# A change to a kernel

A Trainium2 kernel in Tile for eight cores. Each change is traced through the code before it is run; then its result is given, and at the end why.

## The inputs

From the reference program:

~~~python
D_MODEL = 1024
BATCH = 1
SEQ = 256
DEPTH = 1
CHUNK = 64
N_META = 16
POOL_WIDTH = 512
POOL_WINDOWS = (2, 4, 8, 16)
POOL_GROUPS = len(POOL_WINDOWS)
POOL_GROUP_DIM = POOL_WIDTH // POOL_GROUPS
POOL_OUT_DIM = D_MODEL // POOL_GROUPS
CONV_WIDTH = 512
CONV_KERNEL = 31
N_BRANCHES = 2
IN_COLS = POOL_WIDTH + 2 * CONV_WIDTH + N_BRANCHES * D_MODEL
N_EXPERTS = 32
TOP_K = 4
D_EXPERT = D_MODEL
SWIGLU_LIMIT = 7.0
SWIGLU_ALPHA = 1.702
MOE_BLOCK = 256
RMS_EPS = 1e-5
LN_EPS = 1e-5
kernel_name = "hybrid_pool_conformerconv_moe_block"
_drawn_inputs = setup_float32
def setup_float32(seed: int = 0) -> dict:
    key = jax.random.key(0)
    ks = jax.random.split(key, 24)
    f32 = jnp.float32
    n = lambda k, s, sc: jax.random.normal(k, s, f32) * sc
    L_ = DEPTH
    return {
        "x": n(ks[0], (BATCH, SEQ, D_MODEL), 1.0),
        "meta_tokens": n(ks[1], (N_META, D_MODEL), 1.0),
        "norm_mix_g": 1.0 + n(ks[2], (L_, D_MODEL), 0.05),
        "w_in": n(ks[3], (L_, D_MODEL, IN_COLS), D_MODEL ** -0.5),
        "b_in": n(ks[4], (L_, IN_COLS), 0.02),
        "w_pool_grp": n(ks[5], (L_, POOL_GROUPS, POOL_GROUP_DIM, POOL_OUT_DIM), POOL_GROUP_DIM ** -0.5),
        "pool_scale": 1.0 + n(ks[6], (L_, D_MODEL), 0.1),
        "w_dwconv": n(ks[7], (L_, CONV_KERNEL, CONV_WIDTH), CONV_KERNEL ** -0.5),
        "b_dwconv": n(ks[8], (L_, CONV_WIDTH), 0.02),
        "conv_ln_g": 1.0 + n(ks[9], (L_, CONV_WIDTH), 0.05),
        "conv_ln_b": n(ks[10], (L_, CONV_WIDTH), 0.02),
        "w_pw2": n(ks[11], (L_, CONV_WIDTH, D_MODEL), CONV_WIDTH ** -0.5),
        "b_pw2": n(ks[12], (L_, D_MODEL), 0.02),
        "w_out": n(ks[13], (L_, D_MODEL, D_MODEL), D_MODEL ** -0.5),
        "norm_ffn_g": 1.0 + n(ks[14], (L_, D_MODEL), 0.05),
        "router_w": n(ks[15], (L_, D_MODEL, N_EXPERTS), D_MODEL ** -0.5),
        "router_b": n(ks[16], (L_, N_EXPERTS), 0.01),
        "w_gate_up": n(ks[17], (L_, N_EXPERTS, D_MODEL, 2 * D_EXPERT), D_MODEL ** -0.5),
        "b_gate_up": n(ks[18], (L_, N_EXPERTS, 2 * D_EXPERT), 0.02),
        "w_down": n(ks[19], (L_, N_EXPERTS, D_EXPERT, D_MODEL), D_EXPERT ** -0.5),
        "b_down": n(ks[20], (L_, N_EXPERTS, D_MODEL), 0.02),
        "norm_final_g": 1.0 + n(ks[21], (D_MODEL,), 0.05),
    }
def setup_float32(seed=0):
    import zlib
    import numpy as np
    out = dict(_drawn_inputs(seed))
    spreads = {}
    factors = {'b_gate_up': 5.768, 'b_down': 6.568}
    for name, (base, spread) in spreads.items():
        noise = np.random.default_rng([zlib.crc32(name.encode()), seed]).standard_normal(out[name].shape)
        drawn = base * np.exp(spread * noise) if base else spread * noise
        out[name] = __import__('jax').numpy.asarray(drawn.astype(out[name].dtype))
    for name, factor in factors.items():
        out[name] = (out[name] * factor).astype(out[name].dtype)
    return out
def setup_inputs():
    return {k: jnp.asarray(v).astype(jnp.bfloat16) for k, v in setup_float32(0).items()}
~~~

## The kernel

This version passes the check below. Parts that the changes do not touch are left out, as marked.

~~~python
import concourse.bass as bass
from concourse import mybir
from concourse.libnrt import PhysicalAddress, get_dma_mask_from_physical, logical_to_physical_core_id
BF = mybir.dt.bfloat16
F32 = mybir.dt.float32
HF = mybir.dt.float16
ALU = mybir.AluOpType
ACT = mybir.ActivationFunctionType
AX = mybir.AxisListType
C8 = ("core_a", "core_b", "hbm")
RG = [list(range(8))]
D = 1024
NM = 16
L = 272
NE = 4
CAP = 64
EPS = 1e-5
def input_shard_spec():
    return {
        "w_pool_grp": (None, ("core_a", "core_b"), None, "hbm"),
        "pool_scale": (None, C8),
        "w_dwconv": (None, None, C8),
# ... lines 23 to 31 left out
def kernel(tc, ins, outs):
    nc = tc.nc
    out = outs[0]
    def sync_dep(later, earlier, why):
        tc.add_manual_dep(
            later.ins, earlier.ins.name,
            mybir.DependencyInfo(mybir.DependencyClass.Sync, mybir.DependencyReason.DATA),
            reason=why)
    def after(later, earlier):
        tc.add_manual_dep(
            later.ins, earlier.ins.name,
            mybir.DependencyInfo(mybir.DependencyClass.NoSync, mybir.DependencyReason.DATA),
            reason="issue order")
    def later(engine, first):
        class Later:
            def __getattr__(self, name):
                def call(*args, **kw):
                    i_ = getattr(engine, name)(*args, **kw)
                    after(i_, first)
                    return i_
                return call
        return Later()
    import contextlib
    with contextlib.ExitStack() as st:
        cst = st.enter_context(tc.tile_pool(name="cst", bufs=1))
        wp = st.enter_context(tc.tile_pool(name="wp", bufs=2))
        wpc = st.enter_context(tc.tile_pool(name="wpc", bufs=1))
        est = contextlib.ExitStack()
        sb = est.enter_context(tc.tile_pool(name="sb", bufs=1))
        c_all = cst.tile([128, 8, 128], HF, name="c_all")
        mixed_r = sb.tile([128, 256], HF, name="mixed_r")
        recv1 = cst.tile([128, 1024], HF, name="recv1")
        gates = sb.tile([128, 3, 256], HF, name="gates")
        pool_r = sb.tile([64, 256], HF, name="pool_r")
        hn_all = cst.tile([128, 8, 256], HF, name="hn_all")
        g_all = cst.tile([128, 2, 32], F32, name="g_all")
        recv2 = cst.tile([128, 2048], HF, name="recv2")
        o_all = cst.tile([128, 8, 131], F32, name="o_all")
        ones = cst.tile([128, 128], BF, name="ones")
        nc.vector.memset(ones[:], 1.0)
        ident = cst.tile([128, 128], BF, name="ident")
        nc.gpsimd.affine_select(ident[:], ones[:], pattern=[[-1, 128]], base=0, channel_multiplier=1,
                                compare_op=ALU.is_equal, fill=0.0)
        identh = cst.tile([128, 128], HF, name="identh")
        nc.vector.tensor_copy(identh[:], ident[:])
        tri = cst.tile([128, 128], BF, name="tri")
        nc.gpsimd.affine_select(tri[:], ones[:], pattern=[[1, 128]], base=0, channel_multiplier=-1,
                                compare_op=ALU.is_gt, fill=0.0)
        iota1 = cst.tile([128, CAP], F32, name="iota1")
        nc.gpsimd.iota(iota1[:], pattern=[[1, CAP]], base=1, channel_multiplier=0,
                       allow_small_or_imprecise_dtypes=True)
        nhalf = cst.tile([128, 4], F32, name="nhalf")
        nc.vector.memset(nhalf[:], -0.5)
        eps1 = cst.tile([128, 1], F32, name="eps1")
        nc.vector.memset(eps1[:], EPS)
        warm = cst.tile([128, 4], F32, name="warm")
# ... lines 88 to 90 left out
        gu_t, dn_t = [], []
        AHEAD = 12
        sent = []
        def paced(n, **kw):
            i_ = nc.sync.dma_start(**kw)
            at = sent[-1][1] if sent else 0
            done = [j for j, end in sent if end <= at - AHEAD]
            if done:
                sync_dep(i_, done[-1], "pace")
            sent.append((i_, at + n))
        def load_gu(e, pool, ks=range(8)):
            if len(gu_t) == e:
                gu_t.append([])
            for k in ks:
                if k % 2 == 0:
                    t_ = pool.tile([128, 2, 2048], BF, name=f"gu{k}", tag=f"gu{k}")
                    gu_t[e] += [t_[:, 0], t_[:, 1]]
                for h in (slice(0, 1024), slice(1024, 2048)) if e or k else (slice(0, 2048),):
                    paced(4 if e or k else 8, out=gu_t[e][k][:, h], in_=wgu[0, e, k * 128:(k + 1) * 128, h])
        def load_dn(e, pool, pairs=False):
            d_l = []
            for k in range(4):
                if pairs:
                    if k % 2 == 0:
                        t2 = pool.tile([128, 2, 2, 1024], BF, name=f"dnp{k // 2}", tag=f"dnp{k // 2}")
                    t_ = t2[:, k % 2]
                else:
                    t_ = pool.tile([128, 2048], BF, name=f"dn{k}", tag=f"dn{k}")
# ... lines 119 to 123 left out
                else:
                    src = wdn[0, e, :, k * 256:(k + 1) * 256].rearrange("(a p) n -> p a n", p=128)
                    for a, b in ((0, 4), (4, 7), (7, 8)) if k == 3 else ((0, 4), (4, 8)):
                        paced(b - a, out=t_[:, a:b], in_=src[:, a:b])
            dn_t.append(d_l)
        xt = [sb.tile([128, D], BF, name=f"x{i}") for i in range(2)]
        xm = sb.tile([NM, D], BF, name="xm", tag="xm")
        w_in = sb.tile([128, 8, 448], BF, name="w_in")
        wi = ins["w_in"][0].rearrange("(k p) n -> p k n", p=128)
        rows = sb.tile([64, 128], BF, name="rows")
        b5 = sb.tile([1, 448], BF, name="b5")
# ... lines 135 to 155 left out
        bdw = sb.tile([1, 64], BF, name="bdw")
        nc.gpsimd.dma_start(out=bdw[:], in_=ins["b_dwconv"][:, :])
        w_pool = sb.tile([64, 2, 128], BF, name="w_pool")
# ... lines 159 to 164 left out
        ident2 = sb.tile([128, 64], BF, name="ident2")
        nc.vector.tensor_tensor(ident2[:], ident[:, 0:64], ident[:, 64:128], op=ALU.add)
        vpid = nc.vector.partition_id()
        with tc.collective(replica_groups=RG, shared_outs=[c_all[:], gates[:], pool_r[:], mixed_r[:], recv1[:], hn_all[:], g_all[:], recv2[:], o_all[:]],
                           sems=15) as cc:
            s_c, s_r1, s_hn, s_g, s_f0, s_f2, s_f3, s_o0, s_o2, s_o3, s_ga, s_po, s_mx, s_f4, s_o4 = cc.sems
            with tc.psum_pool(name="psA", bufs=8) as pp:
                def bank(dt=F32):
                    n = 512 if dt == F32 else 1024
                    return pp.tile([128, n], dt, name="bank", tag="bank")
                pr_ps = bank(BF)
                nc.tensor.transpose(pr_ps[:, 0:64], rows[:], ident[0:64, 0:64])
                cols = cst.tile([128, 64], F32, name="cols")
# ... lines 178 to 180 left out
                onel = sb.tile([1, L], BF, name="onel")
                nc.vector.memset(onel[:], 1.0)
                ss = sb.tile([128, 3], F32, name="ss")
                nc.vector.memset(ss[:], 1.0)
                junk = sb.tile([128, D], BF, name="junk", tag="tA0")
                junk2 = sb.tile([128, D], BF, name="junk2", tag="tA1")
# ... lines 187 to 189 left out
                junk3 = sb.tile([NM, D], BF, name="junk3", tag="tC")
                nc.scalar.activation(junk3[:], xm[:], ACT.Square, accum_out=ss[0:NM, 2:3])
                rs = sb.tile([128, 3], F32, name="rs")
                nc.vector.tensor_scalar(rs[:], ss[:], 1.0 / D, EPS, op0=ALU.mult, op1=ALU.add)
                pow_i = nc.gpsimd.tensor_tensor(rs[:], rs[:], nhalf[:, 0:3], op=ALU.pow)
                wdiag = sb.tile([128, 16, 64], BF, name="wdiag")
# ... lines 196 to 199 left out
                def pool_dma(**kw):
                    after(nc.gpsimd.dma_start(**kw), wd_i)
                w_pw2 = sb.tile([128, 4, 128], BF, name="w_pw2")
                pool_dma(out=w_pw2[:], in_=ins["w_pw2"][0].rearrange("(p k) n -> p k n", k=4))
                lnr = sb.tile([1, 1024], BF, name="lnr")
                gfr = sb.tile([1, 1024], BF, name="gfr", tag="xm")
# ... lines 206 to 208 left out
                w_out = sb.tile([128, 2, 512], BF, name="w_out")
                pool_dma(out=w_out[:], in_=ins["w_out"][0].rearrange("(h p) n -> p h n", h=2))
                rw = sb.tile([128, 8, 32], BF, name="rw")
                pool_dma(out=rw[:], in_=ins["router_w"][0].rearrange("(p k) n -> p k n", k=8))
                rb = sb.tile([1, 32], BF, name="rb")
                pool_dma(out=rb[:], in_=ins["router_b"][:, :])
                bgu = cst.tile([9, NE, 2, 128], BF, name="bgu")
# ... lines 216 to 218 left out
                e8 = cst.tile([9, 8, 64], BF, name="e8")
                nc.vector.memset(e8[:], 1.0)
                xs = [sb.tile([128, D], HF, name=f"xs{i}", tag=f"tA{i}") for i in range(2)]
                xsm = sb.tile([NM, D], HF, name="xsm", tag="tC")
# ... lines 223 to 226 left out
                xT = sb.tile([128, 8, L], HF, name="xT", tag="tD")
# ... lines 228 to 237 left out
                def proj(c0, t0, n=128):
                    ps = bank()
                    nc.tensor.matmul(ps[0:n, 0:L - t0], b5[:, c0:c0 + n], onel[:, t0:L], start=True, stop=False)
                    for k in range(8):
                        nc.tensor.matmul(ps[0:n, 0:L - t0], w_in[:, k, c0:c0 + n], xT[:, k, t0:L],
                                         start=False, stop=k == 7)
                    return ps
                ps_vg = proj(64, 0)
                a2 = sb.tile([128, 288], HF, name="a2")
                nc.vector.memset(a2[:], 0.0)
                sg = sb.tile([128, L], F32, name="sg", tag="sg")
# ... lines 249 to 251 left out
                ptab = cst.tile([128, 8, 4], F32, name="ptab")
# ... lines 253 to 255 left out
                pcoef = cst.tile([128, 4], F32, name="pcoef")
                vpar = vpid % 2
                w_pool2 = sb.tile([64, 2, 128], BF, name="w_pool2")
# ... lines 259 to 267 left out
                c_sb = sb.tile([128, 128], HF, name="c_sb")
                nc.scalar.copy(c_sb[:], c_ps[:, 0:128])
                inc = cc.remote_dma_broadcast_einops(c_all[:], c_sb[:], remote_sem=s_c, repeat="R p f -> S p R f")
                cc.wait_inc(s_c, inc, acquire=[c_all[:]])
                e1 = cc.last_trigger
                for h in range(2):
                    nc.scalar.activation(gates[:, h, :], proj(192 + h * 128, NM)[:, 0:256], ACT.Sigmoid)
                u = sb.tile([64, L], F32, name="u", tag="u")
                nc.vector.tensor_copy(u[:], ps_u[0:64, 0:L])
                win = [u]
                for i, w in enumerate((1, 2, 4, 8)):
                    s_ = sb.tile([64, L], F32, name=f"win{i}", tag="win", bufs=3)
# ... lines 280 to 283 left out
                for g in range(4):
                    n_ = sb.tile([64, 256], HF if g == 3 else F32, name=f"dacc{g}", tag="dacc", bufs=2)
                    nc.vector.scalar_tensor_tensor(out=n_[:], in0=win[g + 1][:, NM:L], scalar=pcoef[0:64, g:g + 1],
                                                   in1=u[:, NM:L] if g == 0 else dacc[:], op0=ALU.mult,
                                                   op1=ALU.subtract if g == 0 else ALU.add)
                    dacc = n_
                def to_peer(*moves):
                    for arm in tc.SwitchCoreId([mybir.EngineType.Pool], n=128):
                        peer = logical_to_physical_core_id(arm.logical ^ 1, 0, trn_type="TRN2")
                        to = PhysicalAddress.from_phys(peer)
                        mask = get_dma_mask_from_physical(arm.pa.phys, peer)
                        assert mask == 0xffff
                        for dst, src, sem in moves:
                            cc.remote_dma(dst, src[arm.logical % 2], remote_sem=sem, pid=to.pnc, routing_id=to.rid,
                                          dma_engine_mask=mask)
                    for dst, src, sem in moves:
                        cc.wait_inc(sem, 16, acquire=[dst])
                to_peer((gates[:, 2, :], (gates[:, 1, :], gates[:, 0, :]), s_ga), (pool_r[:], [dacc[:]] * 2, s_po))
                def pool_dma1(**kw):
                    after(nc.gpsimd.dma_start(**kw), e1)
                bdn = cst.tile([NE, D], BF, name="bdn")
                pool_dma1(out=bdn[:], in_=ins["b_down"][0])
                gfin = sb.tile([4, 256], BF, name="gfin")
# ... lines 307 to 311 left out
                q4 = cst.tile([4, 4, 32], BF, name="q4")
# ... lines 313 to 316 left out
                q4t = cst.tile([4, 2, 4, 16], BF, name="q4t")
# ... lines 318 to 321 left out
                sel = cst.tile([128, 2, 32], HF, name="sel")
# ... lines 323 to 327 left out
                oddm = sb.tile([128, 2], F32, name="oddm")
                vector.tensor_reduce(out=oddm[:], in_=ident[:].rearrange("p (a h j) -> p h a j", a=4, h=2), axis=AX.XY, op=ALU.add)
                selh = sb.tile([128, 2, 2, 32], HF, name="selh")
                for h in range(2):
                    vector.tensor_scalar(selh[:, h], sel[:], oddm[:, h:h + 1], None, op0=ALU.mult)
                identf = cst.tile([128, 128], F32, name="identf")
                vector.tensor_copy(identf[:], ident[:])
                sel3 = cst.tile([128, 2, 2, 32], F32, name="sel3")
# ... lines 336 to 339 left out
                m4 = sb.tile([128, 128], F32, name="m4")
                id32 = sb.tile([128, 32], F32, name="id32")
# ... lines 342 to 344 left out
                selx = sb.tile([128, 2, 32], BF, name="selx")
# ... lines 346 to 348 left out
                rw32 = sb.tile([128, 8, 32], F32, name="rw32")
                rw_i = nc.gpsimd.tensor_copy(rw32[:], rw[:])
                after(rw_i, e1)
                w_out2 = sb.tile([128, 2, 512], BF, name="w_out2", tag="tD")
# ... lines 353 to 362 left out
                lnf = sb.tile([128, 16], F32, name="lnf")
                lnf_i = nc.scalar.copy(lnf[:], ln_ps[:, 0:16])
                after(nc.scalar.activation(warm[:], nhalf[:], ACT.Silu), lnf_i)
                st6 = sb.tile([128, 2, 6], F32, name="st6")
                mv = sb.tile([128, 2, 2], F32, name="mv")
                cn = sb.tile([128, 2, 512], HF, name="cn", tag="tA0")
                lrs = sb.tile([128, 2], F32, name="lrs")
                cview = c_all[:].rearrange("p r (t c) -> p t r c", t=2)
                ccop = sb.tile([128, 2, 512], HF, name="ccop", tag="tA1")
# ... lines 372 to 380 left out
                sl = sb.tile([128, 4, 256], HF, name="sl", tag="tC")
# ... lines 382 to 391 left out
                m1 = sb.tile([128, 256], F32, name="m1")
                nc.vector.scalar_tensor_tensor(out=m1[:].unsqueeze(1), in0=ya_ps[:, 0:256].unsqueeze(1), scalar=cols[:, 16:17],
                                               in1=gates[:, bass.ds(2 * vpar, 1), :], op0=ALU.mult, op1=ALU.mult)
                m2 = sb.tile([128, 256], F32, name="m2", tag="sg")
                nc.vector.scalar_tensor_tensor(out=m2[:].unsqueeze(1), in0=yb_ps[:, 0:256].unsqueeze(1), scalar=cols[:, 17:18],
                                               in1=gates[:, bass.ds(2 - vpar, 1), :], op0=ALU.add, op1=ALU.mult)
                mixed = sb.tile([128, 256], HF, name="mixed")
                nc.vector.tensor_tensor(mixed[:], m1[:], m2[:], op=ALU.add)
                to_peer((mixed_r[:], [mixed[:]] * 2, s_mx))
                part1 = sb.tile([128, 1024], HF, name="part1", tag="tC")
                pps = [bank(), bank()]
                for h, m_ in enumerate((mixed, mixed_r)):
                    for t in range(2):
                        nc.tensor.matmul(pps[t][:], m_[:, t * 128:(t + 1) * 128], w_out2[:, h, :], start=h == 0, stop=h == 1)
                nc.scalar.copy(part1[:, 0:512], pps[0][:])
                nc.vector.tensor_copy(part1[:, 512:1024], pps[1][:])
                inc = cc.remote_dma_broadcast_einops(recv1[:], part1[:], remote_sem=s_r1,
                                                     rearrange="R (S j) f -> S (R j) f")
                cc.wait_inc(s_r1, inc, acquire=[recv1[:]])
                gf_ps = bank()
                nc.tensor.matmul(gf_ps[:, 0:192], q4[:].rearrange("a b c -> a (b c)"), gfin[:, 0:192], start=True, stop=True)
                nc.tensor.matmul(gf_ps[:, 192:256], q4t[:].rearrange("a t b c -> a (t b c)"), gfin[:, 192:256], start=True,
                                 stop=True)
                gfb = cst.tile([128, 256], F32, name="gfb")
# ... lines 416 to 418 left out
                rbb = sb.tile([32, 32], F32, name="rbb")
# ... lines 420 to 443 left out
                hq = cst.tile([128, 256], F32, name="hq")
                nc.vector.tensor_copy(hq[:], hq_ps[:, 0:256])
                ssq = sb.tile([128, 1], F32, name="ssq")
                hjunk = sb.tile([128, 256], BF, name="hjunk")
                nc.scalar.activation(hjunk[:], hq_ps[:, 0:256], ACT.Square, accum_out=ssq[:])
                hgT = sb.tile([128, 8, 32], F32, name="hgT", tag="u")
# ... lines 450 to 453 left out
                hrs = sb.tile([128, 1], F32, name="hrs")
                nc.vector.tensor_scalar(hrs[:], sm_ps[:, 0:1], 1.0 / D, EPS, op0=ALU.mult, op1=ALU.add)
                nc.gpsimd.tensor_tensor(hrs[:], hrs[:], nhalf[:, 0:1], op=ALU.pow)
                hnq = sb.tile([128, 256], HF, name="hnq")
                nc.vector.tensor_scalar(hnq[:], hq[:], hrs[:], None, op0=ALU.mult)
                inc = cc.remote_dma_broadcast_einops(hn_all[:], hnq[:], remote_sem=s_hn,
                                                     repeat="R (i j) f -> S (R j) i f", sizes={"j": 16})
                cc.wait_inc(s_hn, inc, acquire=[hn_all[:]])
                lg_ps = bank()
                for k in range(8):
                    nc.tensor.matmul(lg_ps[0:32, 0:32], hgT[:, k, :], rw32[:, k, :], start=k == 0, stop=k == 7)
                lg = sb.tile([32, 32], F32, name="lg")
                nc.vector.scalar_tensor_tensor(out=lg[:], in0=lg_ps[0:32, 0:32], scalar=hrs[0:32, :], in1=rbb[:],
                                               op0=ALU.mult, op1=ALU.add)
                m8 = sb.tile([32, 8], F32, name="m8")
                nc.vector.max(out=m8[:], in_=lg[:])
                nm = sb.tile([32, 1], F32, name="nm")
                nc.vector.tensor_scalar(nm[:], m8[:, 0:1], -1.0, None, op0=ALU.mult)
                ex = sb.tile([32, 32], F32, name="ex")
                nc.scalar.activation(ex[:], lg[:], ACT.Exp, bias=nm[:])
                exm = sb.tile([32, 32], F32, name="exm")
                es = sb.tile([32, 1], F32, name="es")
# ... lines 476 to 478 left out
                gt = sb.tile([32, 32], F32, name="gt")
                nc.vector.tensor_scalar(gt[:], exm[:], es[:], None, op0=ALU.mult)
                inc = cc.remote_dma_broadcast_einops(g_all[:], gt[:], remote_sem=s_g,
                                                     repeat="R (t j) e -> S (R j) t e", sizes={"j": 16})
                cc.wait_inc(s_g, inc, acquire=[g_all[:]])
            est.close()
            wp3 = st.enter_context(tc.tile_pool(name="wp3", bufs=1, reuse_waits="tile"))
            lt = st.enter_context(tc.tile_pool(name="lt", bufs=1, reuse_waits="tile"))
# ... lines 487 to 489 left out
            with tc.psum_pool(name="acc", bufs=1) as pacc, tc.psum_pool(name="pf", bufs=1) as pf, \
                    tc.psum_pool(name="psB", bufs=3) as pp:
                def bank(dt=F32):
                    n = 512 if dt == F32 else 1024
                    return pp.tile([128, n], dt, name="bankB", tag="bankB")
                g4 = lt.tile([128, 2, 4], F32, name="g4")
                nc.vector.tensor_copy(g4[:], g_all[:, :, bass.ds(vpid * 4, 4)])
                g4b = lt.tile([128, 2, 4], BF, name="g4b")
                nc.vector.tensor_copy(g4b[:], g4[:])
                mk = lt.tile([128, 2, 4], BF, name="mk")
# ... lines 500 to 504 left out
                pos = lt.tile([128, 8], F32, name="pos")
                nc.vector.scalar_tensor_tensor(out=pos[:], in0=rk_ps[:, 0:8], scalar=1.0,
                                               in1=mk[:].rearrange("p t e -> p (t e)"), op0=ALU.add, op1=ALU.mult)
                S = lt.tile([128, 8, CAP], HF, name="S")
                nc.vector.tensor_tensor(S[:], iota1[:].unsqueeze(1).to_broadcast([128, 8, CAP]),
                                        pos[:].unsqueeze(2).to_broadcast([128, 8, CAP]), op=ALU.is_equal)
                xg = lt.tile([128, 8, NE * CAP], HF, name="xg")
# ... lines 512 to 522 left out
                sgT = lt.tile([128, NE, 2, 128], HF, name="sgT")
                for t in range(2):
                    Sg = lt.tile([128, NE, 2, CAP], HF, name=f"Sg{t}")
# ... lines 526 to 535 left out
                cntf = lt.tile([1, 8], F32, name="cntf")
                nc.vector.tensor_copy(cntf[:, 0:4], rk_ps[0:1, 8:12])
                nc.vector.tensor_reduce(out=cntf[:, 4:5], in_=rk_ps[0:1, 8:12], axis=AX.X, op=ALU.max)
                cnt_i = lt.tile([1, 8], mybir.dt.int32, name="cnt_i")
                nc.vector.tensor_copy(cnt_i[:, 0:5], cntf[:, 0:5])
                cnt = nc.values_load(cnt_i[0:1, 4:5], min_val=0, max_val=256)
                g4T = lt.tile([4, 2, 128], BF, name="g4T")
# ... lines 543 to 546 left out
                acc = [[pacc.tile([128, 512], F32, name=f"acc{t}{h}") for h in range(2)] for t in range(2)]
# ... lines 548 to 551 left out
                def act(pg, pu, sfx, last=False):
                    n = 1 if sfx else 2
                    ga = lt.tile([128, 512], HF, name="ga" + sfx, bufs=n)
                    nc.vector.tensor_scalar(ga[:], pg[:], 7.0, None, op0=ALU.min)
                    sg_ = lt.tile([128, 512], HF, name="sgm" + sfx, bufs=n)
# ... lines 557 to 559 left out
                    up = lt.tile([128, 512], HF, name="up" + sfx, bufs=n)
                    nc.vector.tensor_scalar(up[:], pu[:], 8.0, -6.0, op0=ALU.min, op1=ALU.max)
                    nc.vector.tensor_tensor(ga[:], up[:], ga[:], op=ALU.mult)
                    av = lt.tile([128, 8, CAP], HF, name="av" + sfx, bufs=n)
# ... lines 564 to 582 left out
                def down(av, dw, sfx=""):
                    py = bank()
                    for k in range(8):
                        for h in range(2):
                            nc.tensor.matmul(py[h * 64:(h + 1) * 64, :], av[:, k, :],
                                             dw[k // 2][:, k % 2, :].rearrange("p (q h f) -> p q h f", h=2,
                                                                                               f=128)[:, :, h, :],
                                             start=k == 0, stop=k == 7, tile_position=(0, h * 64), skip_group_check=True)
                    ysb = lt.tile([128, 512], HF, name="ysb" + sfx, bufs=1 if sfx else 2)
                    nc.scalar.copy(ysb[:], py[:])
                    return ysb
                def combine(sc, ysb):
                    for t in range(2):
                        for h in range(2):
                            nc.tensor.matmul(acc[t][h][:], sc(t)[h * 64:(h + 1) * 64, :],
                                             ysb[h * 64:(h + 1) * 64, :], start=False, stop=False,
                                             tile_position=(h * 64, 0), skip_group_check=True)
                def down_q(c, av, py, k0=0, ks=8, kn=None):
                    for k in range(k0, kn or ks):
                        for h in range(2):
                            nc.tensor.matmul(py[h * 64:(h + 1) * 64, 0:128], av[:, k, :],
                                             dn_t[NE - 1][c][:, k, h * 128:(h + 1) * 128], start=k == 0, stop=k == ks - 1,
                                             tile_position=(0, h * 64), skip_group_check=True)
                    if kn:
                        return
                    yq = lt.tile([128, 128], HF, name="yq", bufs=2)
                    if c == 1:
                        nc.vector.tensor_copy(yq[:], py[:, 0:128])
                    else:
                        nc.scalar.copy(yq[:], py[:, 0:128])
                    return yq
                def combine_q(c, yq):
                    for t in range(2):
                        for h in range(2):
                            nc.tensor.matmul(acc[t][h][:, c * 128:(c + 1) * 128], sgT[h * 64:(h + 1) * 64, NE - 1, t, :],
                                             yq[h * 64:(h + 1) * 64, :], start=False, stop=True,
                                             tile_position=(h * 64, 0), skip_group_check=True)
                fgu_ = wp.tile([128, 2, 2048], BF, name="gu0", tag="gu0")
                fgu = [fgu_[:, k] for k in range(2)]
                fdn = [wp.tile([128, 2048], BF, name=f"dn{k}", tag=f"dn{k}") for k in range(4)]
                def overflow():
                    with tc.If(cnt > CAP, preferred_fallthrough_block=False), tc.For_i(0, NE, 1) as e:
                        pe = lt.tile([128, 2], F32, name="pe")
                        nc.vector.tensor_copy(pe[:].unsqueeze(2), pos[:].rearrange("p (t e) -> p t e", t=2)[:, :, bass.ds(e, 1)])
                        ge = lt.tile([128, 2], F32, name="ge")
                        nc.vector.tensor_copy(ge[:].unsqueeze(2), g4[:, :, bass.ds(e, 1)])
                        be = lt.tile([9, 2, 128], BF, name="be")
                        nc.vector.tensor_copy(be[:], bgu[:, bass.ds(e, 1)].rearrange("m a g p -> m (a g) p"))
                        ce = nc.values_load(cnt_i[0:1, bass.ds(e, 1)], min_val=0, max_val=256)
                        with tc.For_i(CAP, ce, CAP):
                            nc.vector.tensor_scalar(pe[:], pe[:], -float(CAP), None, op0=ALU.add)
                            So = lt.tile([128, 2, CAP], HF, name="So")
                            nc.vector.tensor_tensor(So[:], iota1[:].unsqueeze(1).to_broadcast([128, 2, CAP]),
                                                    pe[:].unsqueeze(2).to_broadcast([128, 2, CAP]), op=ALU.is_equal)
                            Sgo = lt.tile([128, 2, 2, CAP], HF, name="Sgo")
# ... lines 638 to 646 left out
                            xo = lt.tile([128, 8, CAP], HF, name="xo")
# ... lines 648 to 653 left out
                            sgo = lt.tile([128, 2, 128], HF, name="sgo")
# ... lines 655 to 659 left out
                            with tc.For_i(0, 8, 2) as k:
                                xk = lt.tile([128, 2, CAP], HF, name="xk")
# ... lines 662 to 678 left out
                f_a = pf.tile([128, 512], F32, name="f_a")
                PC = ((0, 512, 0), (512, 256, 65), (768, 256, 98))
                fjunk = lt.tile([128, 128], BF, name="fjunk")
                oq = lt.tile([128, 131], F32, name="oq")
                def residual(p, ps):
                    c0, n, _ = PC[p]
                    for s in range(4):
                        q, o = divmod(c0 + s * n // 4, 256)
                        nc.tensor.matmul(ps[s * 32:(s + 1) * 32, 0:n // 4], identf[:, q * 32:(q + 1) * 32],
                                         hq[:, o:o + n // 4], start=True, stop=False, tile_position=(0, s * 32),
                                         skip_group_check=True)
                def sum_f(p, ps):
                    c0, n, _ = PC[p]
                    for t in range(2):
                        for s in range(4):
                            q, o = divmod(c0 + s * n // 4, 256)
                            o += q * 512 + t * 256
                            nc.tensor.matmul(ps[s * 32:(s + 1) * 32, 0:n // 4], sel[:, t, :], recv2[:, o:o + n // 4],
                                             start=False, stop=t == 1, tile_position=(0, s * 32), skip_group_check=True)
                def send_o(p, ps_sq, ps_g, sem):
                    c0, n, o = PC[p]
                    w = n // 4
                    nc.scalar.activation(fjunk[:, 0:w], ps_sq[:, 0:w], ACT.Square, accum_out=oq[:, o + w // 2:o + w // 2 + 1])
                    nc.vector.tensor_tensor(oq[:, o:o + w // 2].bitcast(BF), ps_g[:, 0:w], gfb[:, c0 // 4:c0 // 4 + w],
                                            op=ALU.mult)
                    r = slice(o, o + w // 2 + 1)
                    return cc.remote_dma_broadcast_einops(o_all[:, :, r], oq[:, r], remote_sem=sem,
                                                          repeat="R (i j) f -> S (R j) i f", sizes={"j": 16})
                def residual3(ps):
                    for t in range(2):
                        for s in range(4):
                            nc.tensor.matmul(ps[t * 64 + (s // 2) * 32:t * 64 + (s // 2) * 32 + 32, 0:64], sel3[:, t, s % 2, :],
                                             hq[:, s * 64:(s + 1) * 64], start=s % 2 == 0, stop=False,
                                             tile_position=(0, t * 64 + (s // 2) * 32), skip_group_check=True)
                def sum_f3(t, ps):
                    for s in (0, 2, 1, 3):
                        o = 1536 + t * 256 + s * 64
                        nc.tensor.matmul(ps[t * 64 + (s // 2) * 32:t * 64 + (s // 2) * 32 + 32, 0:64], sel[:, s % 2, :],
                                         recv2[:, o:o + 64], start=False, stop=s % 2 == 1,
                                         tile_position=(0, t * 64 + (s // 2) * 32), skip_group_check=True)
                def send_o3(t, ps_sq, ps_g, sem):
                    p = slice(t * 64, (t + 1) * 64)
                    nc.scalar.activation(fjunk[p, 0:64], ps_sq[p, 0:64], ACT.Square, accum_out=oq[p, 130:131])
                    nc.vector.tensor_tensor(oq[p, 98:130].bitcast(BF), ps_g[p, 0:64], gfb[p, 192:256], op=ALU.mult)
                    return cc.remote_dma_broadcast_einops(o_all[:, t * 4:(t + 1) * 4, 98:131], oq[p, 98:131], remote_sem=sem,
                                                          repeat="R (i j) f -> S (R j) i f", sizes={"j": 16})
                def send_f(qs, sem):
                    r = slice(qs[0] * 512, (qs[-1] + 1) * 512)
                    return cc.remote_dma_broadcast_einops(
                        recv2[:, r], part2[:, qs[0]:qs[-1] + 1].rearrange("p q t f -> p (q t f)"), remote_sem=sem,
                        rearrange="R (S j) f -> S (R j) f")
                def send_f3(t, sem):
                    o = 1536 + t * 256
                    return cc.remote_dma_broadcast_einops(recv2[:, o:o + 256], part2[:, 3, t], remote_sem=sem,
                                                          rearrange="R (S j) f -> S (R j) f")
                def evac(c0, c1, ts=(0, 1)):
                    for t in ts:
                        for h, cp in ((0, nc.vector.tensor_copy), (1, nc.scalar.copy)):
                            cp(part2[:, c0:c1, t, h * 128:(h + 1) * 128],
                               acc[t][h][:, c0 * 128:c1 * 128].rearrange("p (q f) -> p q f", f=128))
                def keep_warm(n):
                    for _ in range(n):
                        nc.tensor.matmul(f_a[:, 256:512], identh[:], xg[:, 0, :], start=False, stop=True,
                                         skip_group_check=True)
                with tc.manual_schedule(engines={mybir.EngineType.PE}):
# ... lines 744 to 756 left out
                    av3 = next(g[3])
                    combine(lambda t: sgT[:, 2, t, :], y2)
                    keep_warm(6)
                    part2 = lt.tile([128, 4, 2, 256], HF, name="part2")
                    ps = bank(HF)
                    nc.tensor.transpose(ps[0:64, 0:128], av3[:, 7, :], identh[:])
                    avT = lt.tile([64, 128], HF, name="avT")
                    nc.vector.tensor_copy(avT[:], ps[0:64, 0:128])
                    y0 = down_q(0, av3, bank())
                    y1 = down_q(1, av3, bank())
                    combine_q(0, y0)
                    combine_q(1, y1)
                    evac(0, 2)
                    inc0 = send_f([0, 1], s_f0)
                    ps = bank()
                    nc.tensor.matmul(ps[:, 0:256], avT[:], sgT[0:64, NE - 1].rearrange("p t n -> p (t n)"), start=True,
                                     stop=True)
                    avS = lt.tile([128, 256], HF, name="avS")
                    nc.vector.tensor_copy(avS[:], ps[:, 0:256])
                    f_b = bank()
                    residual(1, f_b)
                    y2 = down_q(2, av3, bank())
                    py = bank()
                    down_q(3, av3, py, 0, 7, 4)
                    combine_q(2, y2)
                    evac(2, 3)
                    inc2 = send_f([2], s_f2)
                    y3 = down_q(3, av3, py, 4, 7)
                    for t in range(2):
                        for h in range(2):
                            nc.tensor.matmul(acc[t][h][:, 384:512], avS[:, t * 128:(t + 1) * 128],
                                             dn_t[NE - 1][3][:, 7, h * 128:(h + 1) * 128], start=False, stop=False,
                                             skip_group_check=True)
                    combine_q(3, y3)
                    inc3 = []
                    for t, sem in ((0, s_f3), (1, s_f4)):
                        evac(3, 4, (t,))
                        inc3.append(send_f3(t, sem))
                    cc.wait_inc(s_f0, inc0, acquire=[recv2[:, 0:1024]])
                    sum_f(0, f_a)
                    inco0 = send_o(0, f_a, f_a, s_o0)
# ... lines 798 to 800 left out
                    residual(1, f_e)
                    cc.wait_inc(s_f2, inc2, acquire=[recv2[:, 1024:1536]])
                    sum_f(1, f_b)
                    sum_f(1, f_e)
                    residual3(f_d)
                    inco2 = send_o(1, f_b, f_e, s_o2)
                    inco3 = []
                    for t, sf, so in ((0, s_f3, s_o3), (1, s_f4, s_o4)):
                        cc.wait_inc(sf, inc3[t], acquire=[recv2[:, 1536 + t * 256:1792 + t * 256]])
                        sum_f3(t, f_c)
                        sum_f3(t, f_d)
                        inco3.append(send_o3(t, f_c, f_d, so))
                cc.wait_inc(s_o0, inco0, acquire=[o_all[:, :, 0:65]])
                cc.wait_inc(s_o2, inco2, acquire=[o_all[:, :, 65:98]])
                for t, so in ((0, s_o3), (1, s_o4)):
                    cc.wait_inc(so, inco3[t], acquire=[o_all[:, t * 4:(t + 1) * 4, 98:131]])
                ssp = lt.tile([128, 2], F32, name="ssp")
                nc.vector.tensor_reduce(out=ssp[:], in_=o_all[:, :, 64:98:33].rearrange("p (s t) k -> p t s k", t=2),
                                        axis=AX.XY, op=ALU.add)
                ssp_i = nc.vector.tensor_scalar(ssp[:], ssp[:], 1.0 / D, EPS, op0=ALU.mult, op1=ALU.add)
                oo = lt.tile([128, 2, 4, 256], BF, name="oo", tag="xg")
# ... lines 822 to 824 left out
                for t in range(2):
                    sst = lt.tile([128, 1], F32, name=f"sst{t}")
                    sst_i = nc.vector.tensor_reduce(out=sst[:], in_=o_all[:, t * 4:(t + 1) * 4, 130], axis=AX.X, op=ALU.add)
                    after(sst_i, ssp_i)
                    nc.scalar.activation(sst[:], sst[:], ACT.Sqrt, scale=1.0 / D, bias=ssp[:, t:t + 1])
                    nc.vector.reciprocal(sst[:], sst[:])
                    nc.vector.tensor_scalar(oo[:, t, 0:2].rearrange("p q (s f) -> p (q s) f", s=2), ob01[:, t, :, 0:128],
                                            sst[:], None, op0=ALU.mult)
                    nc.scalar.activation(oo[:, t, 2].rearrange("p (s f) -> p s f", s=4), ob01[:, t, :, 130:194], ACT.Copy,
                                         scale=sst[:])
                    if t == 0:
                        nc.sync.dma_start(out=ov[:, t, 0:512], in_=oo[:, t, 0:2].rearrange("p q f -> p (q f)"))
                    nc.vector.tensor_scalar(oo[:, t, 3].rearrange("p (s f) -> p s f", s=4),
                                            ob[:, t * 4:(t + 1) * 4, 196:260], sst[:], None, op0=ALU.mult)
                    q = 0 if t else 2
                    nc.sync.dma_start(out=ov[:, t, q * 256:1024], in_=oo[:, t, q:4].rearrange("p q f -> p (q f)"))
~~~

## The check

Each version is built for the chip and then run in the instruction-level simulator with its race detector on. The run must end, and the outputs must be finite and agree with the reference within bounds. A version can fail by a data race, a semaphore race, a deadlock, NaN or inf, wrong values, a read of memory that it has not written, or a refusal by the build. The simulator fills memory that was never written with NaN and refuses most reads of bytes that still belong to an earlier tile. Tile gives a tile its slot at its first write; tiles of one tag take their slots in the order in which the code first writes them, while other ready work may be reordered; a deadlock over slots is found when the kernel is built. The race detector takes semaphore waits and drains, with what follows from them, as order. Queue order serves between TensorE's matmuls and transposes, except in the row-tile case below; on another engine it does not order a compute instruction's write after an earlier compute instruction's read, whatever the distance. It also counts as data races, when nothing orders them, two engines on one PSUM bank and 32-partition quadrant, reads included; two matmuls from different row tiles of one tiling mode into one bank and quadrant; and two Pool instructions in which different Q7 cores both read or both write the same 16 partitions, the cores being counted from each operand's start partition. A wait on an engine's compute instruction covers its earlier compute instructions. Most reads of SBUF or PSUM bytes last written under another tensor's name are refused, padding included.

## Change 1, to the kernel above

~~~diff
--- before.py
+++ after.py
@@ -123,7 +123,7 @@
                         paced(4, out=t_[:, a], in_=wdn[0, e, (2 * k + a) * 128:(2 * k + a + 1) * 128, :])
                 else:
                     src = wdn[0, e, :, k * 256:(k + 1) * 256].rearrange("(a p) n -> p a n", p=128)
-                    for a, b in ((0, 4), (4, 7), (7, 8)) if k == 3 else ((0, 4), (4, 8)):
+                    for a, b in ((0, 4), (4, 6), (6, 7), (7, 8)) if k == 3 else ((0, 4), (4, 8)):
                         paced(b - a, out=t_[:, a:b], in_=src[:, a:b])
             dn_t.append(d_l)
         xt = [sb.tile([128, D], BF, name=f"x{i}") for i in range(2)]
@@ -166,8 +166,8 @@
         nc.vector.tensor_tensor(ident2[:], ident[:, 0:64], ident[:, 64:128], op=ALU.add)
         vpid = nc.vector.partition_id()
         with tc.collective(replica_groups=RG, shared_outs=[c_all[:], gates[:], pool_r[:], mixed_r[:], recv1[:], hn_all[:], g_all[:], recv2[:], o_all[:]],
-                           sems=15) as cc:
-            s_c, s_r1, s_hn, s_g, s_f0, s_f2, s_f3, s_o0, s_o2, s_o3, s_ga, s_po, s_mx, s_f4, s_o4 = cc.sems
+                           sems=13) as cc:
+            s_c, s_r1, s_hn, s_g, s_f0, s_f2, s_f3, s_f4, s_o0, s_o3, s_o4, s_gp, s_mx = cc.sems
             with tc.psum_pool(name="psA", bufs=8) as pp:
                 def bank(dt=F32):
                     n = 512 if dt == F32 else 1024
@@ -287,18 +287,17 @@
                                                    in1=u[:, NM:L] if g == 0 else dacc[:], op0=ALU.mult,
                                                    op1=ALU.subtract if g == 0 else ALU.add)
                     dacc = n_
-                def to_peer(*moves):
+                def to_peer(sem, *moves):
                     for arm in tc.SwitchCoreId([mybir.EngineType.Pool], n=128):
                         peer = logical_to_physical_core_id(arm.logical ^ 1, 0, trn_type="TRN2")
                         to = PhysicalAddress.from_phys(peer)
                         mask = get_dma_mask_from_physical(arm.pa.phys, peer)
                         assert mask == 0xffff
-                        for dst, src, sem in moves:
+                        for dst, src in moves:
                             cc.remote_dma(dst, src[arm.logical % 2], remote_sem=sem, pid=to.pnc, routing_id=to.rid,
                                           dma_engine_mask=mask)
-                    for dst, src, sem in moves:
-                        cc.wait_inc(sem, 16, acquire=[dst])
-                to_peer((gates[:, 2, :], (gates[:, 1, :], gates[:, 0, :]), s_ga), (pool_r[:], [dacc[:]] * 2, s_po))
+                    cc.wait_inc(sem, 16 * len(moves), acquire=[dst for dst, src in moves])
+                to_peer(s_gp, (gates[:, 2, :], (gates[:, 1, :], gates[:, 0, :])), (pool_r[:], [dacc[:]] * 2))
                 def pool_dma1(**kw):
                     after(nc.gpsimd.dma_start(**kw), e1)
                 bdn = cst.tile([NE, D], BF, name="bdn")
@@ -397,7 +396,7 @@
                                                in1=gates[:, bass.ds(2 - vpar, 1), :], op0=ALU.add, op1=ALU.mult)
                 mixed = sb.tile([128, 256], HF, name="mixed")
                 nc.vector.tensor_tensor(mixed[:], m1[:], m2[:], op=ALU.add)
-                to_peer((mixed_r[:], [mixed[:]] * 2, s_mx))
+                to_peer(s_mx, (mixed_r[:], [mixed[:]] * 2))
                 part1 = sb.tile([128, 1024], HF, name="part1", tag="tC")
                 pps = [bank(), bank()]
                 for h, m_ in enumerate((mixed, mixed_r)):
@@ -611,8 +610,8 @@
                     else:
                         nc.scalar.copy(yq[:], py[:, 0:128])
                     return yq
-                def combine_q(c, yq):
-                    for t in range(2):
+                def combine_q(c, yq, ts=(0, 1)):
+                    for t in ts:
                         for h in range(2):
                             nc.tensor.matmul(acc[t][h][:, c * 128:(c + 1) * 128], sgT[h * 64:(h + 1) * 64, NE - 1, t, :],
                                              yq[h * 64:(h + 1) * 64, :], start=False, stop=True,
@@ -759,9 +758,9 @@
                     keep_warm(6)
                     part2 = lt.tile([128, 4, 2, 256], HF, name="part2")
                     ps = bank(HF)
-                    nc.tensor.transpose(ps[0:64, 0:128], av3[:, 7, :], identh[:])
-                    avT = lt.tile([64, 128], HF, name="avT")
-                    nc.vector.tensor_copy(avT[:], ps[0:64, 0:128])
+                    nc.tensor.transpose(ps[:, 0:128], av3[:, 6:8, :].rearrange("p a s -> p (a s)"), identh[:])
+                    avT = lt.tile([128, 128], HF, name="avT")
+                    nc.vector.tensor_copy(avT[:], ps[:, 0:128])
                     y0 = down_q(0, av3, bank())
                     y1 = down_q(1, av3, bank())
                     combine_q(0, y0)
@@ -769,27 +768,32 @@
                     evac(0, 2)
                     inc0 = send_f([0, 1], s_f0)
                     ps = bank()
-                    nc.tensor.matmul(ps[:, 0:256], avT[:], sgT[0:64, NE - 1].rearrange("p t n -> p (t n)"), start=True,
-                                     stop=True)
-                    avS = lt.tile([128, 256], HF, name="avS")
-                    nc.vector.tensor_copy(avS[:], ps[:, 0:256])
+                    for a in range(2):
+                        nc.tensor.matmul(ps[:, a * 256:(a + 1) * 256], avT[a * 64:(a + 1) * 64, :],
+                                         sgT[a * 64:(a + 1) * 64, NE - 1].rearrange("p t n -> p (t n)"), start=a == 0,
+                                         stop=a == 1, tile_position=(a * 64, 0), skip_group_check=True)
+                    avS = lt.tile([128, 2, 256], HF, name="avS")
+                    nc.vector.tensor_copy(avS[:].rearrange("p a n -> p (a n)"), ps[:])
                     f_b = bank()
                     residual(1, f_b)
                     y2 = down_q(2, av3, bank())
                     py = bank()
-                    down_q(3, av3, py, 0, 7, 4)
                     combine_q(2, y2)
+                    down_q(3, av3, py, 0, 6, 4)
                     evac(2, 3)
                     inc2 = send_f([2], s_f2)
-                    y3 = down_q(3, av3, py, 4, 7)
-                    for t in range(2):
-                        for h in range(2):
-                            nc.tensor.matmul(acc[t][h][:, 384:512], avS[:, t * 128:(t + 1) * 128],
-                                             dn_t[NE - 1][3][:, 7, h * 128:(h + 1) * 128], start=False, stop=False,
-                                             skip_group_check=True)
-                    combine_q(3, y3)
+                    y3 = down_q(3, av3, py, 4, 6)
+                    def scattered(a, ts):
+                        for t in ts:
+                            for h in range(2):
+                                nc.tensor.matmul(acc[t][h][:, 384:512], avS[:, a, t * 128:(t + 1) * 128],
+                                                 dn_t[NE - 1][3][:, 6 + a, h * 128:(h + 1) * 128], start=False, stop=False,
+                                                 skip_group_check=True)
+                    scattered(0, (0, 1))
                     inc3 = []
                     for t, sem in ((0, s_f3), (1, s_f4)):
+                        scattered(1, (t,))
+                        combine_q(3, y3, (t,))
                         evac(3, 4, (t,))
                         inc3.append(send_f3(t, sem))
                     cc.wait_inc(s_f0, inc0, acquire=[recv2[:, 0:1024]])
@@ -803,15 +807,14 @@
                     sum_f(1, f_b)
                     sum_f(1, f_e)
                     residual3(f_d)
-                    inco2 = send_o(1, f_b, f_e, s_o2)
+                    inco0 += send_o(1, f_b, f_e, s_o0)
                     inco3 = []
                     for t, sf, so in ((0, s_f3, s_o3), (1, s_f4, s_o4)):
                         cc.wait_inc(sf, inc3[t], acquire=[recv2[:, 1536 + t * 256:1792 + t * 256]])
                         sum_f3(t, f_c)
                         sum_f3(t, f_d)
                         inco3.append(send_o3(t, f_c, f_d, so))
-                cc.wait_inc(s_o0, inco0, acquire=[o_all[:, :, 0:65]])
-                cc.wait_inc(s_o2, inco2, acquire=[o_all[:, :, 65:98]])
+                cc.wait_inc(s_o0, inco0, acquire=[o_all[:, :, 0:98]])
                 for t, so in ((0, s_o3), (1, s_o4)):
                     cc.wait_inc(so, inco3[t], acquire=[o_all[:, t * 4:(t + 1) * 4, 98:131]])
                 ssp = lt.tile([128, 2], F32, name="ssp")
@@ -827,14 +830,13 @@
                     sst_i = nc.vector.tensor_reduce(out=sst[:], in_=o_all[:, t * 4:(t + 1) * 4, 130], axis=AX.X, op=ALU.add)
                     after(sst_i, ssp_i)
                     nc.scalar.activation(sst[:], sst[:], ACT.Sqrt, scale=1.0 / D, bias=ssp[:, t:t + 1])
-                    nc.vector.reciprocal(sst[:], sst[:])
+                    rst = lt.tile([128, 1], F32, name=f"rst{t}")
+                    nc.vector.reciprocal(rst[:], sst[:])
                     nc.vector.tensor_scalar(oo[:, t, 0:2].rearrange("p q (s f) -> p (q s) f", s=2), ob01[:, t, :, 0:128],
-                                            sst[:], None, op0=ALU.mult)
+                                            sst[:], None, op0=ALU.divide)
                     nc.scalar.activation(oo[:, t, 2].rearrange("p (s f) -> p s f", s=4), ob01[:, t, :, 130:194], ACT.Copy,
-                                         scale=sst[:])
-                    if t == 0:
-                        nc.sync.dma_start(out=ov[:, t, 0:512], in_=oo[:, t, 0:2].rearrange("p q f -> p (q f)"))
+                                         scale=rst[:])
+                    nc.sync.dma_start(out=ov[:, t, 0:512], in_=oo[:, t, 0:2].rearrange("p q f -> p (q f)"))
                     nc.vector.tensor_scalar(oo[:, t, 3].rearrange("p (s f) -> p s f", s=4),
-                                            ob[:, t * 4:(t + 1) * 4, 196:260], sst[:], None, op0=ALU.mult)
-                    q = 0 if t else 2
-                    nc.sync.dma_start(out=ov[:, t, q * 256:1024], in_=oo[:, t, q:4].rearrange("p q f -> p (q f)"))
+                                            ob[:, t * 4:(t + 1) * 4, 196:260], sst[:], None, op0=ALU.divide)
+                    nc.sync.dma_start(out=ov[:, t, 512:1024], in_=oo[:, t, 2:4].rearrange("p q f -> p (q f)"))
~~~

### Trace

1. The hunks, in order.
- `load_dn`: for k == 3 the pieces become (0,4), (4,6), (6,7), (7,8).
- `cc.sems`: 15 becomes 13; s_ga and s_po become s_gp, and s_o2 goes.
- `to_peer`: one semaphore per call, with a wait of 16 * len(moves).
- `combine_q`: takes `ts`.
- PE tail: the transpose covers chunks 6 and 7; avT is [128,128]; two matmuls fill the two halves of bank `ps`; avS is [128,2,256].
- `down_q(3, ...)`: runs over 6 chunks, with `combine_q(2, y2)` moved in front of it. `scattered` adds chunks 6 and 7.
- The second output send goes on s_o0, with one wait over columns 0:98.
- Final scaling: new `rst{t}`, `ALU.divide` by sst, and two stores per t.

2. Do the new pieces still cover the eight chunks? The widths 4+2+1+1 make 8, without overlap. `paced` receives b - a, so its running total ends where it did. The loads write the same tile, and chunks 6 and 7 are read later as `dn_t[NE - 1][3][:, 6 + a, ...]`. Covered.

3. Do the semaphore names match? s_c, s_r1, s_hn, s_g, s_f0, s_f2, s_f3, s_f4, s_o0, s_o3, s_o4, s_gp, s_mx are 13 names for `sems=13`. The printed uses of s_ga, s_po and s_o2 are all replaced.

4. Can the wait on s_gp be met by the wrong increments? The first `to_peer` has two moves, each adding 16, and the wait is 32, the sum of both. No lower threshold is waited for, so a mixture of partial increments cannot release it. The Trainium skill's warning about two DMAs in flight on one semaphore concerns waiting for one of them at an intermediate value; here only the full count is waited for. The s_mx call has one move and waits 16. Both destinations, `gates[:, 2, :]` and `pool_r[:]`, are in the acquire list.

5. s_o0 now receives two sends. `inco0 += send_o(1, f_b, f_e, s_o0)` sums the counts, and the only wait comes after both, acquiring columns 0:98. PC gives part 0 columns 0 to 64 and part 1 columns 65 to 97, so 0:98 is exact. No early wait on s_o0 is printed. This closes like step 4.

6. Is the wider transpose legal? `av3[:, 6:8, :]` flattens to 2 * 64 = 128 columns, so the output is [128,128] HF in `bank(HF)`, matching the HF input. Rows 0 to 63 are chunk 6's slots and rows 64 to 127 chunk 7's. avT is fully written by the copy before either half is read. `sgT[64:128, NE - 1]` is also read by `combine_q` at h = 1, so that half is meant to be filled (its writes are left out).

7. The two matmuls into `ps`, by hand. `ps = bank()` is [128,512] F32: 2048 bytes, exactly one bank.
- a = 0: lhsT avT[0:64], rhs sgT[0:64] with 2 * 128 = 256 columns, output ps[:, 0:256], tile_position (0, 0), start True.
- a = 1: lhsT avT[64:128], rhs sgT[64:128], output ps[:, 256:512], tile_position (64, 0), start False, stop True.
For the accumulate bits: the first clears the bank's bits in all four quadrants and sets those of columns 0:256. The second then finds columns 256:512 clear and overwrites. The values would be right in sequence.

8. Is anything ordering those two writes? Both have K = 64 and M = 128: one tiling mode of 64-row tiles, at rows 0 and 64, so different row tiles. Both outputs span partitions 0 to 127, hence all four quadrants of the same bank. The Trainium skill's PSUM page states that different row tiles may not access one bank at the same time, that software must synchronise them, and that two such writes in one bank and quadrant were measured to raise the collision, disjoint addresses included. Disjoint columns therefore do not help.

9. Could a wait fall between them? They are consecutive TensorE instructions in the loop `for a in range(2)`. The second needs avT and sgT, which the first already needs, so no new wait on another engine lies between. These two TensorE writes get only queue order, which serves except across row tiles of one tiling mode in one bank and quadrant. `tc.manual_schedule` on PE keeps the written order but adds no semaphore. `skip_group_check=True` concerns group checks, not order. The contrast with `combine_q` is clear: there h = 0 goes to acc[t][0] and h = 1 to acc[t][1], separate tiles and banks. The old code had one matmul from row tile 0 only. This pair is an unordered write pair in one bank and quadrant.

10. Remaining PE changes. `down_q(3, av3, py, 0, 6, 4)` runs k = 0 to 3, starting at 0, and returns; `down_q(3, av3, py, 4, 6)` runs 4 and 5, stopping at 5. `scattered(0, ...)` adds chunk 6 and `scattered(1, (t,))` chunk 7, each once per t and h, before `evac(3, 4, (t,))`. All 8 chunks are counted once. avS[:, a, t*128:(t+1)*128] matches the layout a * 256 + t * 128. The order of `bank()` calls and of the first writes to their tiles is unchanged, so the bankB tiles take their slots in the same order as before, and `combine_q(2, y2)` moved earlier only waits for y2's copy.

11. The final scaling. sst becomes the square root; `rst` is its reciprocal, written before the ScalarE `scale=rst[:]` reads it. VectorE divides by sst, a [128,1] F32 pointer scalar, which is the same value as multiplying by the reciprocal. The in-place reciprocal is gone, so sst keeps one final writer, ScalarE. The stores 0:512 and 512:1024 cover each t. Values hold; added space is a few hundred bytes per partition.

12. Forecast: the arithmetic and semaphore merges hold, but the pair in step 9 occurs on every schedule, with nothing able to order it. It should be reported as a data race on one PSUM bank. No earlier certain refusal appears in the printed lines.

Verdict before the run: it fails with a data race (chance of passing: 5 in 100).

### Result

The version failed with a data race.

~~~text
concourse.bass_interp.WorkerRaceCondition: Worker process crashed during simulation: 1 (exit code 1), 2 (exit code 1), 3 (exit code 1), 4 (exit code 1), 5 (exit code 1), 6 (exit code 1), 7 (exit code 1), 8 (exit code 1)
Worker 1 raised bass_rust.PsumBankConflict: PSUM bank conflict (core 0): PE WRITE(bankB_2119) and the earlier PE WRITE(bankB_2119) both use PSUM bank 5, partitions 0-31, and nothing orders them: the earlier instruction is PE instruction #1747 and engine PE is only synchronized with PE instructions through #1729. PSUM collision: two Tensor Engine matmuls from different row tiles (stationary operands at SBUF partitions 0 and 64, tiling mode 64x128) write the same PSUM bank quadrant (partitions 0-127 and 0-127) without ordering. The PE array runs different row tiles of one tiling mode concurrentl [cut]
Prior Instruction I-2120 :  PE Matmult out=[dt.float32@bankB_2119_set:[[512, 128], [1, 256]]] in=[dt.float16@sgT_1185_set+768:[[1024, 64], [1, 256]], dt.float16@avT_2066_set:[[128, 64], [1, 128]]] start_tensor_calc=True stop_tensor_calc=False tile_size=(64, 128) tile_position=(0, 0) ldweights=False  layer=timed_kernel
Current Instruction I-2121 :  PE Matmult out=[dt.float32@bankB_2119_set+256:[[512, 128], [1, 256]]] in=[dt.float16@sgT_1185_set+66304:[[1024, 64], [1, 256]], dt.float16@avT_2066_set+8192:[[128, 64], [1, 128]]] start_tensor_calc=False stop_tensor_calc=True tile_size=(64, 128) tile_position=(64, 0) ldweights=False  update:S[PE_88]+=2 layer=timed_kernel
Prior Instruction Traceback:
File "kernel.py", line 772, in kernel
nc.tensor.matmul(ps[:, a * 256:(a + 1) * 256], avT[a * 64:(a + 1) * 64, :],
~~~

## Trying a fix

Step 8 found this fault. Current I-2121 (SBUF partition 64, output offset 256) and prior I-2120 (partition 0), mode 64x128, both write bankB_2119 in PSUM bank 5. PE is synchronized only through #1729, not the prior #1747. Each row tile needs its own PSUM tile.

~~~diff
--- before.py
+++ after.py
@@ -768,11 +768,11 @@
                     evac(0, 2)
                     inc0 = send_f([0, 1], s_f0)
-                    ps = bank()
+                    avS = lt.tile([128, 2, 256], HF, name="avS")
                     for a in range(2):
-                        nc.tensor.matmul(ps[:, a * 256:(a + 1) * 256], avT[a * 64:(a + 1) * 64, :],
-                                         sgT[a * 64:(a + 1) * 64, NE - 1].rearrange("p t n -> p (t n)"), start=a == 0,
-                                         stop=a == 1, tile_position=(a * 64, 0), skip_group_check=True)
-                    avS = lt.tile([128, 2, 256], HF, name="avS")
-                    nc.vector.tensor_copy(avS[:].rearrange("p a n -> p (a n)"), ps[:])
+                        ps = bank()
+                        nc.tensor.matmul(ps[:, 0:256], avT[a * 64:(a + 1) * 64, :],
+                                         sgT[a * 64:(a + 1) * 64, NE - 1].rearrange("p t n -> p (t n)"), start=True,
+                                         stop=True, tile_position=(a * 64, 0))
+                        nc.vector.tensor_copy(avS[:, a, :], ps[:, 0:256])
                     f_b = bank()
                     residual(1, f_b)
~~~

Two live PSUM tiles never share a bank, and a reused slot waits for the copy that empties it, so the row tiles cannot collide. SBUF space is unchanged. The extra bankB tile shifts the use of the three slots, but f_b, y2 and py wait only for copies already traced. Left-out lines assign f_c, f_d and f_e, and faults after instruction #1747 may still be hidden; both risks look small. Chance of passing: 85 in 100.

The patched version stopped with an error in the simulator.

~~~text
concourse.bass_interp.WorkerFailure: Worker process crashed during simulation: 1 (exit code 1), 2 (exit code 1), 3 (exit code 1), 4 (exit code 1), 6 (exit code 1), 7 (exit code 1), 8 (exit code 1)
Worker 1 raised NotImplementedError: DVE TensorScalarPtr out=[dt.bfloat16@oo_2275_set:[[2048, 128], [1, 512]]] in=[dt.bfloat16@o_all_114_set:[[2096, 128], [524, 4], [1, 128]], dt.float32@sst0_2276_set:[[1, 128], [1, 1]]] op0=AluOpType.divide reverse0=False op1=AluOpType.bypass reverse1=False apply_transpose=False is_tensor_scalar_addr=False is_scalar_tensor_tensor=False is_tensor_tensor_scan=False negate_second_output=False  update:S[DVE_88]++1 layer=timed_kernel: divide has no VectorE implementation on trn2 (neuron-cc rejects it); use GpSimd
(The other workers' errors are in this exception's `raised`, and on stderr.)
~~~

### A second try, on top of the first

The first try's fault is gone: no bank conflict is reported, and the run reached the final scaling. A second fault, which the race had hidden, now shows. The message names a DVE TensorScalarPtr with op0=AluOpType.divide, output oo_2275 with 512 elements per partition, inputs o_all_114 as 4 runs of 128 and the scalar sst0_2276. That is the tensor_scalar into oo[:, t, 0:2] at t = 0. The change turned its op0=ALU.mult into ALU.divide, which has no VectorE implementation on trn2. The tensor_scalar into oo[:, t, 3] makes the same slip, and both recur at t = 1. A repair has to supply a multiply by the reciprocal. The reciprocal is already in rst{t}, which the ScalarE copy uses, so VectorE can keep both operations without moving them to GpSimd.

~~~diff
--- before.py
+++ after.py
@@ -834,9 +834,9 @@
                     nc.vector.reciprocal(rst[:], sst[:])
                     nc.vector.tensor_scalar(oo[:, t, 0:2].rearrange("p q (s f) -> p (q s) f", s=2), ob01[:, t, :, 0:128],
-                                            sst[:], None, op0=ALU.divide)
+                                            rst[:], None, op0=ALU.mult)
                     nc.scalar.activation(oo[:, t, 2].rearrange("p (s f) -> p s f", s=4), ob01[:, t, :, 130:194], ACT.Copy,
                                          scale=rst[:])
                     nc.sync.dma_start(out=ov[:, t, 0:512], in_=oo[:, t, 0:2].rearrange("p q f -> p (q f)"))
                     nc.vector.tensor_scalar(oo[:, t, 3].rearrange("p (s f) -> p s f", s=4),
-                                            ob[:, t * 4:(t + 1) * 4, 196:260], sst[:], None, op0=ALU.divide)
+                                            ob[:, t * 4:(t + 1) * 4, 196:260], rst[:], None, op0=ALU.mult)
                     nc.sync.dma_start(out=ov[:, t, 512:1024], in_=oo[:, t, 2:4].rearrange("p q f -> p (q f)"))
~~~

Both VectorE scalings now multiply by rst, as the passing kernel multiplied by its in-place reciprocal, so the values match. The reciprocal is written before its three readers, and Tile orders the reads after it. No tile, count or space changes. The run had already got as far as this scaling, so what can remain is a fault in what comes after it, such as the rest of the scaling, the last stores, the closing semaphore counts or the numerical comparison. Chance of passing: 93 in 100.

The patched version passed the check.

The pass confirms separate banks for the row tiles, multiplications by `rst` and the wider transpose; the patched version was not run on a chip. Both faults are cured, giving up the shared bank, the single copy into `avS` and the divides. "Each row tile needs its own PSUM tile" is too strong: an ordering wait or one shared row tile also serves.

## Why change 1 failed

The first deciding rule is that queue order does not serve between TensorE writes from different row tiles of one tiling mode to one bank and quadrant; it stands in the message and in the Trainium skill's PSUM page. Disjoint columns do not lift it. Before the change one matmul, from row tile 0 alone, wrote columns 0:256 of the bank, so there was no pair to order.

The second rule comes from the simulator's message: divide has no VectorE implementation on trn2. Both `tensor_scalar` scalings by `sst` broke it, hidden behind the race because they run later. Before the change they multiplied by a reciprocal taken in place.

The bank fault is real on a chip too: the skill page records measured collisions between row tiles in one bank and quadrant, with error 1004 at four or more fp32 columns per matmul.

The trace in hindsight. Step 8 decided the first fault, with step 9 ruling out a wait in between. Step 8 overstates one point: the page's measurements at disjoint columns are of two different engines, and its row-tile measurement does not say whether the columns were disjoint. It is the message, with outputs at columns 0:256 and 256:512, that shows disjoint columns do not help.

Step 11 is false in "VectorE divides by sst, a [128,1] F32 pointer scalar, which is the same value as multiplying by the reciprocal": VectorE has no divide on trn2, and a divide would equal the multiplication only up to rounding. This fault was missed before the run and would have failed the version by itself. Step 12 carries it on in saying that the arithmetic holds.

Step 10 is false in "`combine_q(2, y2)` moved earlier only waits for y2's copy": its matmuls write the `acc` banks that `evac(0, 2)` reads just before on VectorE and ScalarE, so they wait for those reads too. The `bank()` order was indeed unchanged by the change; the patched version adds one call.

Step 6's filling of `sgT[64:128, NE - 1]` and step 2's load of the chunk tiles rested partly on left-out lines. The transpose, semaphore merges, split load and separate `rst` are kept in the patched version, which passed.

To carry over. When one matmul is split into several that share a PSUM bank and 32-partition quadrant, compare the start partitions of their stationary operands: different row tiles of one tiling mode need an ordering wait, an explicit drain, or separate banks or quadrants, even at disjoint columns. When an operation is swapped, check also that its engine implements the new one.
